# A change to a kernel

A Trainium2 kernel in raw Bass. Each change is traced through the code before it is run; then its result is given, and at the end why.

## The inputs

From the reference program:

~~~python
D_MODEL = 1024
BATCH = 1
SEQ = 1024
DEPTH = 1
RET_HEADS = 4
RET_DK = 128
RET_DV = 256
GLA_HEADS = 4
GLA_DK = 128
GLA_DV = 256
GLA_GATE_RANK = 16
GLA_GATE_NORMALIZER = 16.0
CHUNK = 128
N_BRANCHES = 2
N_EXPERTS = 16
EC_CAPACITY_FACTOR = 2
D_FF = 2816
ROPE_THETA = 10000.0
NORM_EPS = 1e-6
RET_QK = RET_HEADS * RET_DK
RET_V = RET_HEADS * RET_DV
GLA_QK = GLA_HEADS * GLA_DK
GLA_V = GLA_HEADS * GLA_DV
IN_SPLITS = (RET_QK, RET_QK, RET_V, RET_V,
             GLA_QK, GLA_QK, GLA_V, GLA_V, 2 * GLA_GATE_RANK,
             N_BRANCHES * D_MODEL)
D_IN = sum(IN_SPLITS)
kernel_name = 'hybrid_retention_gla_ec_moe_encoder'
_drawn_inputs = setup_inputs
def setup_inputs(seed: int = 0) -> dict:
    key = jax.random.key(seed)
    ks = jax.random.split(key, 24)
    L, D = DEPTH, D_MODEL
    f32 = jnp.float32
    def dense(k, shape, fan_in):
        return jax.random.normal(k, shape, f32) * fan_in ** -0.5
    def gain(k, shape):
        return 1.0 + 0.02 * jax.random.normal(k, shape, f32)
    gamma0 = 1.0 - 2.0 ** (-5.0 - np.arange(RET_HEADS))
    logit0 = jnp.asarray(np.log(gamma0) - np.log1p(-gamma0), f32)
    return {
        'x': jax.random.normal(ks[0], (BATCH, SEQ, D), f32),
        'positions': jnp.broadcast_to(jnp.arange(SEQ, dtype=jnp.int32), (BATCH, SEQ)),
        'norm_mix': gain(ks[1], (L, D)),
        'w_in': dense(ks[2], (L, D, D_IN), D),
        'ret_decay_fwd': logit0 + 0.05 * jax.random.normal(ks[3], (L, RET_HEADS), f32),
        'ret_decay_bwd': logit0 + 0.05 * jax.random.normal(ks[4], (L, RET_HEADS), f32),
        'ret_norm': gain(ks[5], (L, RET_V)),
        'gla_gate_w_fwd': dense(ks[6], (L, GLA_GATE_RANK, GLA_QK), GLA_GATE_RANK),
        'gla_gate_b_fwd': 0.1 * jax.random.normal(ks[7], (L, GLA_QK), f32),
        'gla_gate_w_bwd': dense(ks[8], (L, GLA_GATE_RANK, GLA_QK), GLA_GATE_RANK),
        'gla_gate_b_bwd': 0.1 * jax.random.normal(ks[9], (L, GLA_QK), f32),
        'gla_norm': gain(ks[10], (L, GLA_V)),
        'w_branch_ret': dense(ks[11], (L, RET_V, D), RET_V),
        'w_branch_gla': dense(ks[12], (L, GLA_V, D), GLA_V),
        'w_out': dense(ks[13], (L, D, D), D),
        'norm_ffn': gain(ks[14], (L, D)),
        'w_router': dense(ks[15], (L, D, N_EXPERTS), D),
        'w_gate': dense(ks[16], (L, N_EXPERTS, D, D_FF), D),
        'w_up': dense(ks[17], (L, N_EXPERTS, D, D_FF), D),
        'w_down': dense(ks[18], (L, N_EXPERTS, D_FF, D), D_FF),
        'norm_final': gain(ks[19], (D,)),
    }
def setup_inputs(seed=0):
    import zlib
    import numpy as np
    out = dict(_drawn_inputs(seed))
    spreads = {}
    factors = {'ret_norm': 5.868,
     'gla_gate_b_fwd': 4.179,
     'gla_gate_b_bwd': 4.279,
     'gla_norm': 6.069,
     'norm_ffn': 3.961,
     'norm_final': 2.833}
    for name, (base, spread) in spreads.items():
        noise = np.random.default_rng([zlib.crc32(name.encode()), seed]).standard_normal(out[name].shape)
        drawn = base * np.exp(spread * noise) if base else spread * noise
        out[name] = jnp.asarray(drawn.astype(out[name].dtype))
    for name, factor in factors.items():
        out[name] = (out[name] * factor).astype(out[name].dtype)
    return out
~~~

## The kernel

This version passes the check below. Parts that the changes do not touch are left out, as marked.

~~~python
from contextlib import ExitStack
import numpy as np
import concourse.bass as bass
from concourse import mybir
ALU = mybir.AluOpType
ACT = mybir.ActivationFunctionType
F32 = mybir.dt.float32
F32R = mybir.dt.float32r
I32 = mybir.dt.int32
U32 = mybir.dt.uint32
AX_X = mybir.AxisListType.X
P = 128
SEQ = 1024
D = 1024
NT = SEQ // P
KC = D // P
# ... lines 17 to 23 left out
EPS = 1e-6
QK_SCALE = DK ** -0.5
GATE_NORMALIZER = 16.0
COLS = 256
# ... lines 28 to 38 left out
    half = DK // 2
# ... lines 40 to 56 left out
        self.eng, self.sem, self.base, self.n = eng, sem, 0, 0
# ... lines 58 to 64 left out
    def link(self, ins):
        self.mark(ins)
        self.wait()
def inverse_root(nc, chain, out, root, square, scratch):
    chain.link(nc.vector.reciprocal(out, root))
    chain.link(nc.vector.tensor_tensor(scratch, out, out, ALU.mult))
    chain.link(nc.vector.tensor_tensor(scratch, scratch, square, ALU.mult))
    chain.link(nc.vector.tensor_scalar(scratch, scratch, -0.5, 1.5, ALU.mult, ALU.add))
    chain.link(nc.vector.tensor_tensor(out, out, scratch, ALU.mult))
def product(nc, out, x, w, x_at, w_at, chunks=KC, start=True, stop=True):
    for kc in range(chunks):
        for xi, wi in ((0, 0), (0, 1), (1, 0)):
            last = nc.tensor.matmul(out, x_at(x[xi], kc), w_at(w[wi], kc),
                                    start=start and kc == 0 and (xi, wi) == (0, 0),
                                    stop=stop and kc == chunks - 1 and (xi, wi) == (1, 0))
    return last
def normalize_input(nc, sems, x_in, x, norm_mix, consts, cst, hT):
    with ExitStack() as ctx:
        sb = lambda n, s, d=F32: ctx.enter_context(nc.sbuf_tensor(n, s, d))
        sem = lambda n: sems.enter_context(nc.semaphore(n))
# ... lines 85 to 87 left out
        stat = sb("n1_stat", [P, 5, NT])
        val = sb("n1_val", [P, 2, 4, P])
        tp = [ctx.enter_context(nc.psum_tensor(f"n1_tp{b}", [P, 4, P], F32)) for b in range(2)]
        small_in = sem("n1_small_in")
        squared = sem("n1_squared")
        rooted = sem("n1_rooted")
        meaned = sem("n1_meaned")
        dve_chain = sem("n1_dve_chain")
        normed = sem("n1_normed")
# ... lines 97 to 100 left out
        ident = cst[:, C_IDENT:C_IDENT + P]
        with nc.Block() as block:
            @block.sync
            def _(sp):
                sp.dma_start(x_sb[:, 0, :], x[0, 0:P, :]).then_inc(x_in[0], 16)
                sp.dma_start(cst[:], consts).then_inc(small_in, 16)
                sp.dma_start(gain[:], norm_mix).then_inc(small_in, 16)
                for t in range(1, NT):
                    sp.dma_start(x_sb[:, t, :], x[0, t * P:(t + 1) * P, :]).then_inc(x_in[t], 16)
            @block.scalar
            def _(act):
                def split_high(u):
                    act.wait_ge(scaled, u + 1)
                    t, c0 = u // 2, 4 * (u % 2)
                    nc.scalar.activation(hT[0][:, c0:c0 + 4, t * P:(t + 1) * P], val[:, u % 2],
                                         ACT.Copy).then_inc(high, 1)
                act.wait_ge(small_in, 32)
                for t in range(NT):
                    act.wait_ge(x_in[t], 16)
                    nc.scalar.activation(xn[:, t, :], x_sb[:, t, :], ACT.Square,
                                         accum_out=stat[:, 0, t:t + 1]).then_inc(squared, 1)
                    act.wait_ge(meaned, t + 1)
                    nc.scalar.activation(stat[:, 1, t:t + 1], stat[:, 3, t:t + 1], ACT.Sqrt).then_inc(rooted, 1)
                    for half in range(2) if t else ():
                        split_high(2 * (t - 1) + half)
                for half in range(2):
                    split_high(2 * (NT - 1) + half)
# ... lines 128 to 160 left out
            def _(pe):
                pe.wait_ge(small_in, 32)
                for u in range(2 * NT):
                    t = u // 2
                    pe.wait_ge(normed, t + 1)
                    if u >= 2:
                        pe.wait_ge(scaled, u - 1)
                    for c in range(4):
                        kc = 4 * (u % 2) + c
                        last = nc.tensor.transpose(tp[u % 2][:, c, :], xn[:, t, kc * P:(kc + 1) * P], ident)
                    last.then_inc(transposed, 1)
def heads(nc, sems, branch, w_in, decay, gain_cols, positions, gate_w, gate_b, cst, hT, out_T, gates):
# ... lines 173 to 185 left out
    with ExitStack() as ctx:
        sb = lambda n, s, d=F32: ctx.enter_context(nc.sbuf_tensor(f"{branch}_{n}", s, d))
        sem = lambda n: sems.enter_context(nc.semaphore(f"{branch}_{n}"))
        psum = lambda n, s: ctx.enter_context(nc.psum_tensor(f"{branch}_{n}", s, F32))
        w_raw = sb("w_raw", [P, KC, COLS])
        w_part = [[sb(f"w_part{i}{k}", [P, KC, COLS], F32R) for k in range(2)] for i in range(2)]
# ... lines 192 to 213 left out
        proj = [psum(f"proj{b}", [P, 512]) for b in range(2)]
        work = [psum(f"work{b}", [P, 512]) for b in range(2)]
        out = psum("out", [P, NT, DV])
        w_loaded = sem("w_loaded")
        w_high = sem("w_high")
        w_split = sem("w_split")
        proj_done = sem("proj_done")
        proj_taken = sem("proj_taken")
# ... lines 222 to 228 left out
        rooted = sem("rooted")
# ... lines 230 to 237 left out
        small_in = sem("small_in")
        ident = cst[:, C_IDENT:C_IDENT + P]
# ... lines 240 to 280 left out
        block = ctx.enter_context(nc.Block())
# ... lines 282 to 309 left out
        def _(pool):
            pool.sem_inc(stage_free, 1)
            pool.sem_inc(m_free, 2)
            with pool.Fori(0, HEADS) as h:
                def store_gates(i):
                    pool.wait_ge(proj_taken, 16 * h + proj_unit(DD, i) + 1 + 2)
                    pool.dma_start(gates.rearrange("(t p) n -> p t n", p=P)[
                        :, 2 * i:2 * i + 2, bass.ds(h * COLS + m_out, COLS)], m_stage[:, i % 2]
                        ).then_inc(m_stored, 16)
                    pool.wait_ge(m_stored, 64 * h + 16 * (i + 1))
                    pool.sem_inc(m_free, 1)
                for i in range(4):
                    store_gates(i)
                for i in range(4):
                    wait_taken(pool, h, "flip", i)
                    pool.dma_start(out_T[bass.ds(2 * h + i % 2, 1), :, (i // 2) * 512:(i // 2) * 512 + 512]
                                   .rearrange("a p n -> p (a n)"),
                                   tmp_flat[:, i * 512:(i + 1) * 512]).then_inc(stage_stored, 16)
                pool.wait_ge(stage_stored, 64 * h + 64)
                pool.sem_inc(stage_free, 1)
# ... lines 330 to 463 left out
        def _(dve):
# ... lines 465 to 472 left out
            if ret:
# ... lines 474 to 477 left out
                for h in range(HEADS):
                    chain.link(nc.vector.tensor_scalar(dists[:, h, :], cst[:, C_AHEAD:C_AHEAD + P],
                                                       lt[:, 3, 0, h:h + 1], None, ALU.mult))
                    ins = nc.vector.scalar_tensor_tensor(out=dists[:, h, :], in0=cst[:, C_BEHIND:C_BEHIND + P],
# ... lines 482 to 505 left out
            with dve.Fori(0, HEADS) as h:
# ... lines 507 to 510 left out
                if ret:
# ... lines 512 to 523 left out
                    for k in range(2):
                        ins = nc.vector.tensor_tensor(
# ... lines 526 to 529 left out
                else:
# ... lines 531 to 560 left out
                    for k in range(2):
                        dve.wait_ge(exp_done, 4 * h + 2 + k + 1)
                        nc.vector.tensor_tensor(tmp[:, k, :], tmp[:, k, :], qk_raw[:, 1, :], ALU.mult)
                        ins = nc.vector.tensor_tensor(qw[:, k, :], qw[:, k, :], qk_raw[:, 0, :], ALU.mult)
# ... lines 565 to 568 left out
                for i in range(NT - 1):
                    wait_work(dve, h, "state", i)
                    src = bank("state", i)
# ... lines 572 to 592 left out
                else:
                    for i in range(4):
                        wait_work(dve, h, "score", i)
                        nc.vector.memset(small[:, 3, i:i + 1], 0.0)
                        src = bank("score", i)[:].rearrange("p (n w i) -> p n w i", n=2, w=2)
# ... lines 598 to 623 left out
                dve.wait_ge(rooted, h + 1)
# ... lines 625 to 633 left out
                for half in range(2):
                    dve.wait_ge(out_normed, 2 * h + half + 1)
                    at = slice(4 * half, 4 * half + 4)
# ... lines 637 to 640 left out
        def _(pe):
            ps = lambda h_, u: pe.wait_ge(proj_taken, 16 * h_ + u + 1)
            if not ret:
                pe.wait_ge(small_in, 96)
                for u in range(4):
                    k, half = u // 2, u % 2
# ... lines 647 to 656 left out
            with pe.Fori(0, HEADS) as h:
                def project(tile, i):
                    if i == 0:
                        pe.wait_ge(w_split, 4 * h + tile + 1)
                    pe.wait_ge(proj_taken, 16 * h + proj_unit(tile, i) + 1)
                    w = w_part[tile % 2]
                    if tile == A:
                        c0 = DK * (i // 2)
# ... lines 665 to 670 left out
                    last.then_inc(proj_done, 1)
# ... lines 672 to 677 left out
                if not ret:
                    pe.wait_ge(gate_ready, h + 1)
                    for i in range(4):
                        dst = begin("gate", i)
# ... lines 682 to 690 left out
                if ret:
                    for i in range(4):
                        dst = begin("turn", i)
                        pe.wait_ge(proj_taken, 16 * h + i + 1 + 2)
# ... lines 695 to 697 left out
                else:
                    pe.wait_ge(decay_logs, h + 1)
                    for i in range(4):
                        dst = begin("cum", i)
                        k = i // 2
                        tri = cst[:, (C_UPTO, C_FROM)[k]:(C_UPTO, C_FROM)[k] + P]
                        for n in range(4):
                            c = 4 * (i % 2) + n
                            at = 512 * (2 * (c // 4) + k) + DK * (c % 4)
# ... lines 707 to 711 left out
                if ret:
                    for i in range(2):
                        dst = begin("keys", i)
# ... lines 715 to 721 left out
                else:
# ... lines 723 to 725 left out
                    for i in range(4):
                        dst = begin("keys", i)
                        for n in range(2):
                            for k in range(2):
                                c = 2 * i + n
                                last = nc.tensor.transpose(dst[:, (2 * n + k) * DK:(2 * n + k + 1) * DK],
                                                           tmp[:, k, c * P:(c + 1) * P], ident)
                        last.then_inc(work_done, 1)
                for i in range(NT - 1):
                    dst = begin("state", i)
                    if i == 0:
                        pe.wait_ge(proj_taken, 16 * h + proj_unit(B, 3) + 1 + 2)
                        for j in range(2 if ret else 4):
                            wait_taken(pe, h, "keys", j)
                    for k, c in ((0, i), (1, NT - 1 - i)):
                        last = nc.tensor.matmul(dst[:, k * DV:(k + 1) * DV], kw[:, c, k, :], v_sb[:, c, :],
                                                start=True, stop=True)
                    last.then_inc(work_done, 1)
                if ret:
                    for i in range(2):
                        dst = begin("score", i)
                        for n in range(4):
                            c = slice((4 * i + n) * P, (4 * i + n + 1) * P)
                            last = nc.tensor.matmul(dst[:, n * P:(n + 1) * P], kd[:, 0, c], qd[:, 0, c],
# ... lines 750 to 752 left out
                else:
                    for i in range(4):
                        dst = begin("score", i)
                        for n in range(2):
                            for k in range(2):
                                c = slice((2 * i + n) * P, (2 * i + n + 1) * P)
                                last = nc.tensor.matmul(dst[:, (2 * n + k) * P:(2 * n + k + 1) * P], kd[:, k, c],
                                                        qd[:, k, c], start=True, stop=True)
                        last.then_inc(work_done, 1)
                wait_taken(pe, h, "state", NT - 2)
                for n in range(NT):
                    per_unit = 4 if ret else 2
                    if n % per_unit == 0:
                        wait_taken(pe, h, "score", n // per_unit)
                    c = slice(n * P, (n + 1) * P)
                    terms = [(probs[:, n, :], v_sb[:, n, :])]
                    if n > 0:
                        terms.append((qw[:, 0, c], states[:, 0, n - 1, :]))
                    if n < NT - 1:
                        terms.append((qw[:, 1, c], states[:, 1, n, :]))
                    for j, (x, y) in enumerate(terms):
                        last = nc.tensor.matmul(out[:, n, :], x, y, start=j == 0, stop=j == len(terms) - 1)
                    last.then_inc(out_done, 1)
                for i in range(2, 4):
                    project(DD, i)
                for i in range(4):
                    dst = begin("flip", i)
                    half, e = i // 2, i % 2
                    pe.wait_ge(out_gated, 2 * h + half + 1)
                    for n in range(4):
# ... lines 783 to 802 stand in the diff
        stat = sb("stat", [P, 5, NT])
        logit = sb("logit", [P, NT, EXPERTS])
        peak = sb("peak", [P, 3, NT])
        proj = [psum(f"proj{b}", [P, 512]) for b in range(2)]
        work = [psum(f"work{b}", [P, 4, P]) for b in range(2)]
        logits = psum("logits", [P, NT, EXPERTS])
        turned = [psum(f"turned{b}", [EXPERTS, 4, P]) for b in range(2)]
        w_loaded = sem("w_loaded")
        w_high = sem("w_high")
        w_split = sem("w_split")
        x_loaded = [sem(f"x_loaded{i}") for i in range(2)]
        x_high = sem("x_high")
        x_split = sem("x_split")
        side_in = [sem(f"side_in{i}") for i in range(4)]
# ... lines 817 to 823 stand in the diff
        small_in = sem("small_in")
        squared = sem("squared")
        meaned = sem("meaned")
        rooted = sem("rooted")
        normed = sem("normed")
        h_turned = sem("h_turned")
# ... lines 830 to 988 stand in the diff
            nc.vector.tensor_tensor(logit[:], logits[:], wide(peak[:, 0, :]), ALU.subtract).then_inc(shifted, 1)
            dve.wait_ge(exped, 1)
            chain.link(nc.vector.tensor_reduce(peak[:, 1, :], logit[:], AX_X, ALU.add))
            chain.link(nc.vector.reciprocal(peak[:, 2, :], peak[:, 1, :]))
# ... lines 993 to 1040 stand in the diff
                    last = nc.tensor.transpose(turned[b][:, c, :], logit[:, 4 * b + c, :], ident)
                last.then_inc(aff_turned, 1)
def experts(nc, sems, affinity, cst, x_mid, h_mid, w_gate, w_up, w_down):
    FT = COLS
    TILES = D_FF // FT
    UNITS = 3 * TILES
    RAW, PARTS, AHEAD = 11, 3, 2
    assert UNITS % RAW == 0 and UNITS % PARTS == 0 and D_FF % FT == 0
    order = [("gate", 0), ("up", 0)]
    for i in range(1, TILES):
        order += [("gate", i), ("up", i), ("down", i - 1)]
    order.append(("down", TILES - 1))
    place = {u: k for k, u in enumerate(order)}
    ROUNDS = CAPACITY // 8
    HALVES = (slice(0, KC * FT // 2), slice(KC * FT // 2, KC * FT))
    with ExitStack() as ctx:
        sb = lambda n, s, d=F32: ctx.enter_context(nc.sbuf_tensor(f"e_{n}", s, d))
        sem = lambda n: sems.enter_context(nc.semaphore(f"e_{n}"))
        psum = lambda n, s: ctx.enter_context(nc.psum_tensor(f"e_{n}", s, F32))
        raw = [sb(f"raw{s}", [P, KC * FT]) for s in range(RAW)]
        part = [[sb(f"part{s}{k}", [P, KC * FT], F32R) for k in range(2)] for s in range(PARTS)]
        xg = sb("xg", [P, D])
        xgT = [sb(f"xgT{k}", [P, KC, P], F32R) for k in range(2)]
# ... lines 1064 to 1066 left out
        y_sb = sb("y", [P, D])
        left = [sb(f"left{k}", [EXPERTS, SEQ]) for k in range(2)]
# ... lines 1069 to 1083 left out
        w_high = sem("w_high")
        w_split = sem("w_split")
# ... lines 1086 to 1093 left out
        x_high = sem("x_high")
        x_split = sem("x_split")
# ... lines 1096 to 1104 left out
        ident = cst[:, C_IDENT:C_IDENT + P]
        block = ctx.enter_context(nc.Block())
# ... lines 1107 to 1111 left out
        def _(sp):
            def load(e, k):
                kind, i = order[k]
                if kind == "down":
                    src = w_down[0][bass.ds(e, 1), i * FT:(i + 1) * FT, :].rearrange("e (j p) n -> p (e j) n", p=P)
                    dst = raw[k % RAW][:].rearrange("p (j n) -> p j n", j=2)
                else:
                    w = w_gate if kind == "gate" else w_up
                    src = w[0][bass.ds(e, 1), :, i * FT:(i + 1) * FT].rearrange("e (c p) n -> p (e c) n", p=P)
                    dst = raw[k % RAW][:].rearrange("p (c n) -> p c n", c=KC)
                sp.dma_start(dst, src).then_inc(raw_in[k % RAW], 16)
            for k in range(RAW):
                load(0, k)
            def body(e, last):
                for k in range(UNITS - RAW if last else UNITS):
                    sp.wait_ge(w_split, UNITS * e + k + 1)
                    load(e + (k + RAW) // UNITS, (k + RAW) % UNITS)
            loop(sp, body)
        @block.gpsimd
        def _(pool):
            pool.sem_inc(y_free, 1)
            def carry_wait(at):
                nc.gpsimd.tensor_tensor(pool_idle[:, at:at + 1], cst[:, C_EPS:C_EPS + 1], cst[:, C_EPS:C_EPS + 1],
                                        ALU.add).then_inc(carried, 1)
# ... lines 1136 to 1140 left out
            def body(e, last):
# ... lines 1142 to 1150 left out
                pool.indirect_dma_start(x_mid, bass.IndirectOffsetOnAxis(ap=token_now[:, 0:1], axis=0), y_sb[:], None,
                                        compute_op=ALU.add).then_inc(scattered, 16)
                pool.wait_ge(scattered, 16 * e + 16)
                pool.sem_inc(y_free, 1)
            loop(pool, body)
        @block.scalar
        def _(act):
            act.sem_inc(y_taken, 1)
            def split_high(e, k):
# ... lines 1160 to 1162 left out
                for half in HALVES:
                    nc.scalar.activation(part[k % PARTS][0][:, half], raw[k % RAW][:, half], ACT.Copy
                                         ).then_inc(w_high, 1)
            def x_part(e, u):
                act.wait_ge(x_turned, 2 * e + u + 1)
                nc.scalar.activation(xgT[0][:, 4 * u:4 * u + 4, :], x_turn[u][:], ACT.Copy).then_inc(x_high, 1)
# ... lines 1169 to 1172 left out
            def body(e, last):
                for p in range(UNITS):
                    for i in range(TILES):
# ... lines 1176 to 1178 left out
                        if p == (place["up", i + 1] if i < TILES - 1 else place["down", i]):
                            act.wait_ge(act_turned, TILES * e + i + 1)
                            nc.scalar.activation(actT[0][:], turn[:], ACT.Copy).then_inc(act_high, 1)
# ... lines 1182 to 1198 left out
        def _(dve):
            chain = Chain(dve, dve_chain)
            dve.sem_inc(act_done, 2)
            dve.sem_inc(act_split, 1)
            def split_low(e, k):
                for n, half in enumerate(HALVES):
                    dve.wait_ge(w_high, 2 * UNITS * e + 2 * k + n + 1)
                    ins = nc.vector.tensor_tensor(part[k % PARTS][1][:, half], raw[k % RAW][:, half],
                                                  part[k % PARTS][0][:, half], ALU.subtract)
                ins.then_inc(w_split, 1)
            def x_part(e, u):
                dve.wait_ge(x_high, 2 * e + u + 1)
# ... lines 1211 to 1260 left out
        def _(pe):
# ... lines 1262 to 1266 left out
            def turn_x(e):
                pe.wait_ge(gathered, 16 * e + 16)
                for u in range(2):
                    for c in range(4):
                        kc = 4 * u + c
# ... lines 1272 to 1315 left out
        sb = lambda n, s, d=F32: ctx.enter_context(nc.sbuf_tensor(f"f_{n}", s, d))
        sem = lambda n: sems.enter_context(nc.semaphore(f"f_{n}"))
        x_sb = sb("x", [P, NT, D])
        y_sb = sb("y", [P, NT, D])
        gain_row = sb("gain_row", [P, D])
        stat = sb("stat", [P, 5, NT])
        gain_in = sem("gain_in")
        squared = sem("squared")
        meaned = sem("meaned")
        rooted = sem("rooted")
        normed = sem("normed")
# ... lines 1327 to 1330 left out
            def _(sp):
                for t in range(NT):
                    sp.dma_start(x_sb[:, t, :], x_mid[t * P:(t + 1) * P, :]).then_inc(x_in[t], 16)
                    if t == 0:
                        sp.dma_start(gain_row[:], norm_final.unsqueeze(0).to_broadcast([P, D])).then_inc(gain_in, 16)
                for t in range(NT):
                    sp.wait_ge(normed, t + 1)
                    sp.dma_start(out[0, t * P:(t + 1) * P, :], y_sb[:, t, :]).then_inc(stored, 16)
                sp.wait_ge(stored, 16 * NT)
            @block.scalar
            def _(act):
                for t in range(NT):
                    act.wait_ge(x_in[t], 32)
                    nc.scalar.activation(y_sb[:, t, :], x_sb[:, t, :], ACT.Square,
                                         accum_out=stat[:, 0, t:t + 1]).then_inc(squared, 1)
                    act.wait_ge(meaned, t + 1)
                    nc.scalar.activation(stat[:, 1, t:t + 1], stat[:, 3, t:t + 1], ACT.Sqrt).then_inc(rooted, 1)
            @block.vector
            def _(dve):
                chain = Chain(dve, dve_chain)
                dve.wait_ge(gain_in, 16)
                for t in range(NT):
                    dve.wait_ge(squared, t + 1)
                    nc.vector.tensor_scalar(stat[:, 3, t:t + 1], stat[:, 0, t:t + 1], 1.0 / D, EPS,
                                            ALU.mult, ALU.add).then_inc(meaned, 1)
                    dve.wait_ge(rooted, t + 1)
                    inverse_root(nc, chain, stat[:, 2, t:t + 1], stat[:, 1, t:t + 1],
                                 stat[:, 3, t:t + 1], stat[:, 4, t:t + 1])
                    nc.vector.scalar_tensor_tensor(out=y_sb[:, t, :], in0=x_sb[:, t, :], scalar=stat[:, 2, t:t + 1],
                                                   in1=gain_row[:], op0=ALU.mult, op1=ALU.mult).then_inc(normed, 1)
def build_encoder(nc, x, positions, consts, norm_mix, w_in, decay_fwd, decay_bwd, ret_norm, gate_w_fwd, gate_b_fwd,
                  gate_w_bwd, gate_b_bwd, gla_norm, w_branch_ret, w_branch_gla, w_out, norm_ffn, w_router,
                  w_gate, w_up, w_down, norm_final, out):
    dram = lambda n, s: nc.dram_tensor(n, s, F32, kind="Internal").ap()
    ret_T, gla_T = dram("ret_T", (2 * HEADS, P, SEQ)), dram("gla_T", (2 * HEADS, P, SEQ))
    gates = dram("gates", (SEQ, 2 * D))
    x_mid, h_mid = dram("x_mid", (SEQ, D)), dram("h_mid", (SEQ, D))
    with ExitStack() as sems, nc.sbuf_tensor("cst", [P, N_CONST], F32) as cst:
# ... lines 1369 to 1375 left out
        with nc.sbuf_tensor("affinity", [EXPERTS, SEQ], F32) as affinity:
# ... lines 1377 to 1399 left out
~~~

## The check

Each version is built for the chip and then run in the instruction-level simulator with its race detector on. The run must end, and the outputs must be finite and agree with the reference within bounds. A version can fail by a data race, a semaphore race, a deadlock, NaN or inf, wrong values, a read of memory that it has not written, or a refusal by the build. The simulator fills memory that was never written with NaN and refuses most reads of bytes that still belong to an earlier tile.

## Change 1, to the kernel above

~~~diff
--- before.py
+++ after.py
@@ -783,20 +783,22 @@
                         last = nc.tensor.transpose(dst[:, n * P:(n + 1) * P],
                                                    o_n[:, 4 * half + n, e * P:(e + 1) * P], ident)
                     last.then_inc(work_done, 1)
-def merge_and_route(nc, sems, x, ret_T, gla_T, gates, w_branches, w_out, norm_ffn, w_router, cst, affinity, x_mid, h_mid):
-    PAIRS = D // COLS // 2
+def merge_and_route(nc, sems, x, ret_T, gla_T, gates, w_branches, w_out, norm_ffn, w_router, cst, affinity, x_mid,
+                    h_mid):
+    TILES, BLOCKS, TOK = 12, 4, 2 * P
+    LAST = (3, 7, 11)
     with ExitStack() as ctx:
         sb = lambda n, s, d=F32: ctx.enter_context(nc.sbuf_tensor(f"m_{n}", s, d))
         sem = lambda n: sems.enter_context(nc.semaphore(f"m_{n}"))
         psum = lambda n, s: ctx.enter_context(nc.psum_tensor(f"m_{n}", s, F32))
         w_raw = sb("w_raw", [P, KC, COLS])
         w_part = [[sb(f"w_part{i}{k}", [P, KC, COLS], F32R) for k in range(2)] for i in range(2)]
-        x_raw = sb("x_raw", [P, 2, SEQ])
+        x_raw = sb("x_raw", [P, 2, KC, TOK])
         xT = [sb(f"xT{k}", [P, KC, SEQ], F32R) for k in range(2)]
         merged = sb("merged", [P, NT, D])
         side = sb("side", [P, 4, 2, COLS])
         prod = sb("prod", [P, 2, 2, COLS])
-        h2 = sb("h2", [P, 2, D])
+        h2 = sb("h2", [P, 4, D])
         h2T = sb("h2T", [P, 2, KC, P])
         gain_row = sb("gain_row", [P, D])
         router = sb("router", [P, KC, EXPERTS])
@@ -817,7 +819,6 @@
         proj_done = sem("proj_done")
         proj_taken = sem("proj_taken")
         summed = sem("summed")
-        x_mid_done = sem("x_mid_done")
         merged_T = sem("merged_T")
         m_high = sem("m_high")
         m_low = sem("m_low")
@@ -830,159 +831,179 @@
         h_copied = sem("h_copied")
         logits_done = sem("logits_done")
         x_stored = sem("x_stored")
-        h_stored = sem("h_stored")
+        h_stored = [sem(f"h_stored{i}") for i in range(4)]
         shifted = sem("shifted")
         exped = sem("exped")
         softmaxed = sem("softmaxed")
         aff_turned = sem("aff_turned")
-        aff_done = sem("aff_done")
         dve_chain = sem("dve_chain")
         ident = cst[:, C_IDENT:C_IDENT + P]
         block = ctx.enter_context(nc.Block())
-        tiles = [(phase, g, j) for phase in range(3) for g in range(PAIRS) for j in range(2)]
+        def unit(n, i):
+            return BLOCKS * n + i + 1
         @block.sync
         def _(sp):
-            def load_w(w, c):
-                sp.dma_start(w_raw[:], w[0].rearrange("(c p) n -> p c n", p=P)[:, :, bass.ds(c * COLS, COLS)]
+            def load_w(n):
+                w = (*w_branches, w_out)[n // 4]
+                c = n % 4
+                sp.dma_start(w_raw[:], w[0].rearrange("(c p) n -> p c n", p=P)[:, :, c * COLS:(c + 1) * COLS]
                              ).then_inc(w_loaded, 16)
-            def load_x(n, src):
-                sp.dma_start(x_raw[:, n % 2], src[n % KC]).then_inc(x_loaded[n % 2], 16)
-            for phase, w in enumerate((*w_branches, w_out)):
-                if phase:
-                    sp.wait_ge(w_split, 4 * phase)
-                load_w(w, 0)
-                if phase < 2:
-                    src = (ret_T, gla_T)[phase]
-                    for kc in range(KC):
-                        n = KC * phase + kc
-                        if n >= 2:
-                            sp.wait_ge(x_split, n - 1)
-                        load_x(n, src)
-                if phase == 0:
-                    sp.dma_start(gain_row[:], norm_ffn.to_broadcast([P, D])).then_inc(small_in, 16)
-                    sp.dma_start(router[:], w_router[0].rearrange("(c p) n -> p c n", p=P)).then_inc(small_in, 16)
-                for c in range(1, 4):
-                    sp.wait_ge(w_split, 4 * phase + c)
-                    load_w(w, c)
-            sp.wait_ge(w_split, 12)
-            load_w(w_out, 0)
+            def load_x(b):
+                src = (ret_T, gla_T)[b // BLOCKS].rearrange("k p t -> p k t")
+                if b >= 2:
+                    sp.wait_ge(x_split, b - 1)
+                t0 = (b % BLOCKS) * TOK
+                sp.dma_start(x_raw[:, b % 2], src[:, :, t0:t0 + TOK]).then_inc(x_loaded[b % 2], 16)
+            load_w(0)
+            load_x(0)
+            load_x(1)
+            sp.dma_start(gain_row[:], norm_ffn.to_broadcast([P, D])).then_inc(small_in, 16)
+            sp.dma_start(router[:], w_router[0].rearrange("(c p) n -> p c n", p=P)).then_inc(small_in, 16)
+            for n in range(TILES - 1):
+                sp.wait_ge(w_split, n + 1)
+                load_w(n + 1)
+                if n == 0:
+                    load_x(2)
+                    load_x(3)
+                if n == 1:
+                    load_x(4)
+                    load_x(5)
+                if n == LAST[0]:
+                    load_x(6)
+                    load_x(7)
+            for t in range(NT):
+                if t % 2 == 0:
+                    sp.wait_ge(proj_taken, unit(LAST[2], t // 2))
+                sp.dma_start(x_mid[t * P:(t + 1) * P, :], merged[:, t, :]).then_inc(x_stored, 16)
+                sp.wait_ge(normed, t + 1)
+                sp.dma_start(h_mid[t * P:(t + 1) * P, :], h2[:, t % 4]).then_inc(h_stored[t % 4], 16)
+            sp.wait_ge(x_stored, 16 * NT)
+            for i in range(4):
+                sp.wait_ge(h_stored[i], 16 * (NT // 4))
+        @block.gpsimd
+        def _(pool):
+            for n in range(TILES):
+                for i in range(BLOCKS):
+                    if n:
+                        pool.wait_ge(proj_taken, unit(n - 1, i))
+                    c0 = (n % 4) * COLS + (D if n // 4 == 1 else 0)
+                    src = (gates if n < 8 else x[0]).rearrange("(t p) n -> p t n", p=P)
+                    pool.dma_start(side[:, i], src[:, 2 * i:2 * i + 2, c0:c0 + COLS]).then_inc(side_in[i], 16)
         @block.scalar
         def _(act):
-            act.sem_inc(proj_taken, 4)
-            def split_w(n, at):
+            def split_w(n):
                 act.wait_ge(w_loaded, 16 * (n + 1))
-                nc.scalar.activation(w_part[at][0][:], w_raw[:], ACT.Copy).then_inc(w_high, 1)
-            def load_side(n, phase, c):
-                for i in range(4):
-                    act.wait_ge(proj_taken, 4 * n + i + 1)
-                    src = (gates if phase < 2 else x[0]).rearrange("(t p) n -> p t n", p=P)
-                    act.dma_start(side[:, i], src[:, 2 * i:2 * i + 2,
-                                                  bass.ds(c * COLS + (D if phase == 1 else 0), COLS)]
-                                  ).then_inc(side_in[i], 16)
-            split_w(0, 0)
-            for phase in range(3):
-                if phase < 2:
-                    for kc in range(KC):
-                        n = KC * phase + kc
-                        act.wait_ge(x_loaded[n % 2], 16 * (n // 2 + 1))
-                        if phase == 1 and kc == 0:
-                            act.wait_ge(proj_done, 16)
-                        nc.scalar.activation(xT[0][:, kc, :], x_raw[:, n % 2], ACT.Copy).then_inc(x_high, 1)
-                else:
-                    for u in range(2 * NT):
-                        act.wait_ge(merged_T, u + 1)
-                        t, c0 = u // 2, 4 * (u % 2)
-                        nc.scalar.activation(xT[0][:, c0:c0 + 4, t * P:(t + 1) * P], work[u % 2][:], ACT.Copy
-                                             ).then_inc(m_high, 1)
-                with act.Fori(0, PAIRS) as g:
-                    for j in range(2):
-                        n = 2 * g + (4 * phase + j)
-                        load_side(n, phase, 2 * g + j)
-                        act.wait_ge(proj_done, 4 * n + 1)
-                        split_w(n + 1, (j + 1) % 2)
-            for t in range(NT):
-                act.wait_ge(x_mid_done, 1)
-                if t >= 2:
-                    act.wait_ge(h_stored, 16 * (t - 1))
-                    act.wait_ge(h_turned, 2 * (t - 1))
-                nc.scalar.activation(h2[:, t % 2], merged[:, t, :], ACT.Square,
-                                     accum_out=stat[:, 0, t:t + 1]).then_inc(squared, 1)
-                act.wait_ge(meaned, t + 1)
-                nc.scalar.activation(stat[:, 1, t:t + 1], stat[:, 3, t:t + 1], ACT.Sqrt).then_inc(rooted, 1)
-                for half in range(2):
-                    u = 2 * t + half
-                    act.wait_ge(h_turned, u + 1)
-                    nc.scalar.activation(h2T[:, t % 2, 4 * half:4 * half + 4, :], work[u % 2][:], ACT.Copy
+                nc.scalar.activation(w_part[n % 2][0][:], w_raw[:], ACT.Copy).then_inc(w_high, 1)
+            def split_x(b):
+                act.wait_ge(x_loaded[b % 2], 16 * (b // 2 + 1))
+                t0 = (b % BLOCKS) * TOK
+                nc.scalar.activation(xT[0][:, :, t0:t0 + TOK], x_raw[:, b % 2], ACT.Copy).then_inc(x_high, 1)
+            def split_merged(b):
+                for f in range(4 * b, 4 * b + 4):
+                    act.wait_ge(merged_T, f + 1)
+                    t, c0 = f // 2, 4 * (f % 2)
+                    nc.scalar.activation(xT[0][:, c0:c0 + 4, t * P:(t + 1) * P], work[f % 2][:], ACT.Copy
+                                         ).then_inc(m_high, 1)
+            def mean_squares(b):
+                act.wait_ge(proj_taken, unit(LAST[2], b))
+                for t in (2 * b, 2 * b + 1):
+                    if t >= 4:
+                        act.wait_ge(h_stored[t % 4], 16 * (t // 4))
+                        act.wait_ge(h_turned, 2 * (t - 3))
+                    nc.scalar.activation(h2[:, t % 4], merged[:, t, :], ACT.Square,
+                                         accum_out=stat[:, 0, t:t + 1]).then_inc(squared, 1)
+                act.wait_ge(meaned, b + 1)
+                nc.scalar.activation(stat[:, 1, 2 * b:2 * b + 2], stat[:, 3, 2 * b:2 * b + 2], ACT.Sqrt
+                                     ).then_inc(rooted, 1)
+            def copy_h(b):
+                for f in range(4 * b, 4 * b + 4):
+                    t, half = f // 2, f % 2
+                    act.wait_ge(h_turned, f + 1)
+                    if t >= 2 and half == 0:
+                        act.wait_ge(logits_done, t - 1)
+                    nc.scalar.activation(h2T[:, t % 2, 4 * half:4 * half + 4, :], work[f % 2][:], ACT.Copy
                                          ).then_inc(h_copied, 1)
+            split_w(0)
+            for b in range(BLOCKS):
+                split_x(b)
+            for n in range(TILES):
+                for i in range(BLOCKS):
+                    act.wait_ge(proj_done, unit(n, i))
+                    if n == LAST[0]:
+                        split_x(BLOCKS + i)
+                    if n == LAST[1] and i:
+                        split_merged(i - 1)
+                    if n == LAST[1] + 1 and i == 0:
+                        split_merged(BLOCKS - 1)
+                    if i == 0 and n + 1 < TILES:
+                        split_w(n + 1)
+                    if n == LAST[2]:
+                        mean_squares(i)
+                        if i:
+                            copy_h(i - 1)
+            copy_h(BLOCKS - 1)
             act.wait_ge(shifted, 1)
             nc.scalar.activation(logit[:], logit[:], ACT.Exp).then_inc(exped, 1)
             for b in range(2):
                 act.wait_ge(aff_turned, b + 1)
                 nc.scalar.activation(affinity[:, 512 * b:512 * b + 512].rearrange("e (t p) -> e t p", p=P),
-                                     turned[b][:], ACT.Copy).then_inc(aff_done, 1)
-        @block.gpsimd
-        def _(pool):
-            for t in range(NT):
-                if t == 0:
-                    pool.wait_ge(x_mid_done, 1)
-                pool.dma_start(x_mid[t * P:(t + 1) * P, :], merged[:, t, :]).then_inc(x_stored, 16)
-                pool.wait_ge(normed, t + 1)
-                pool.dma_start(h_mid[t * P:(t + 1) * P, :], h2[:, t % 2]).then_inc(h_stored, 16)
-                pool.wait_ge(h_stored, 16 * (t + 1))
-            pool.wait_ge(x_stored, 16 * NT)
+                                     turned[b][:], ACT.Copy)
         @block.vector
         def _(dve):
             chain = Chain(dve, dve_chain)
-            def split_w(n, at):
+            def split_w(n):
                 dve.wait_ge(w_high, n + 1)
-                nc.vector.tensor_tensor(w_part[at][1][:], w_raw[:], w_part[at][0][:], ALU.subtract
+                nc.vector.tensor_tensor(w_part[n % 2][1][:], w_raw[:], w_part[n % 2][0][:], ALU.subtract
                                         ).then_inc(w_split, 1)
-            split_w(0, 0)
-            for phase in range(3):
-                if phase < 2:
-                    for kc in range(KC):
-                        n = KC * phase + kc
-                        dve.wait_ge(x_high, n + 1)
-                        nc.vector.tensor_tensor(xT[1][:, kc, :], x_raw[:, n % 2], xT[0][:, kc, :], ALU.subtract
-                                                ).then_inc(x_split, 1)
+            def split_x(b):
+                dve.wait_ge(x_high, b + 1)
+                at = (slice(None), slice(None), slice((b % BLOCKS) * TOK, (b % BLOCKS + 1) * TOK))
+                nc.vector.tensor_tensor(xT[1][at], x_raw[:, b % 2], xT[0][at], ALU.subtract).then_inc(x_split, 1)
+            def split_merged(b):
+                for f in range(4 * b, 4 * b + 4):
+                    dve.wait_ge(m_high, f + 1)
+                    at = (slice(None), slice(4 * (f % 2), 4 * (f % 2) + 4), slice(f // 2 * P, (f // 2 + 1) * P))
+                    nc.vector.tensor_tensor(xT[1][at], work[f % 2][:], xT[0][at], ALU.subtract).then_inc(m_low, 1)
+            def take(n, i):
+                dve.wait_ge(proj_done, unit(n, i))
+                dve.wait_ge(side_in[i], 16 * (n + 1))
+                dst = merged[:, 2 * i:2 * i + 2, (n % 4) * COLS:(n % 4 + 1) * COLS]
+                src = proj[i % 2][:].rearrange("p (t n) -> p t n", t=2)
+                if n // 4 == 0:
+                    nc.vector.tensor_tensor(dst, src, side[:, i], ALU.mult).then_inc(proj_taken, 1)
+                elif n // 4 == 1:
+                    nc.vector.tensor_tensor(prod[:, i % 2], src, side[:, i], ALU.mult).then_inc(proj_taken, 1)
+                    dve.wait_ge(proj_taken, unit(n, i))
+                    nc.vector.tensor_tensor(dst, dst, prod[:, i % 2], ALU.add).then_inc(summed, 1)
                 else:
-                    for u in range(2 * NT):
-                        dve.wait_ge(m_high, u + 1)
-                        at = (slice(None), slice(4 * (u % 2), 4 * (u % 2) + 4), slice(u // 2 * P, (u // 2 + 1) * P))
-                        nc.vector.tensor_tensor(xT[1][at], work[u % 2][:], xT[0][at], ALU.subtract
-                                                ).then_inc(m_low, 1)
-                with dve.Fori(0, PAIRS) as g:
-                    for j in range(2):
-                        n = 2 * g + (4 * phase + j)
-                        for i in range(4):
-                            dve.wait_ge(proj_done, 4 * n + i + 1)
-                            dve.wait_ge(side_in[i], 16 * n + 16)
-                            dst = merged[:, 2 * i:2 * i + 2, bass.ds((2 * g + j) * COLS, COLS)]
-                            src = proj[i % 2][:].rearrange("p (t n) -> p t n", t=2)
-                            if phase == 0:
-                                nc.vector.tensor_tensor(dst, src, side[:, i], ALU.mult).then_inc(proj_taken, 1)
-                            elif phase == 1:
-                                nc.vector.tensor_tensor(prod[:, i % 2], src, side[:, i], ALU.mult
-                                                        ).then_inc(proj_taken, 1)
-                                dve.wait_ge(proj_taken, 4 + 4 * n + i + 1)
-                                nc.vector.tensor_tensor(dst, dst, prod[:, i % 2], ALU.add).then_inc(summed, 1)
-                            else:
-                                nc.vector.tensor_tensor(dst, src, side[:, i], ALU.add).then_inc(proj_taken, 1)
-                            if i == 0:
-                                split_w(n + 1, (j + 1) % 2)
-            chain.link(nc.vector.memset(peak[:], 0.0))
-            dve.wait_ge(proj_taken, 4 + 48)
-            dve.sem_inc(x_mid_done, 1)
+                    nc.vector.tensor_tensor(dst, src, side[:, i], ALU.add).then_inc(proj_taken, 1)
+            def norm(b):
+                at = slice(2 * b, 2 * b + 2)
+                dve.wait_ge(squared, 2 * b + 2)
+                nc.vector.tensor_scalar(stat[:, 3, at], stat[:, 0, at], 1.0 / D, EPS, ALU.mult, ALU.add
+                                        ).then_inc(meaned, 1)
+                dve.wait_ge(rooted, b + 1)
+                inverse_root(nc, chain, stat[:, 2, at], stat[:, 1, at], stat[:, 3, at], stat[:, 4, at])
+                for t in (2 * b, 2 * b + 1):
+                    nc.vector.scalar_tensor_tensor(out=h2[:, t % 4], in0=merged[:, t, :], scalar=stat[:, 2, t:t + 1],
+                                                   in1=gain_row[:], op0=ALU.mult, op1=ALU.mult).then_inc(normed, 1)
+            split_w(0)
+            for b in range(BLOCKS):
+                split_x(b)
             dve.wait_ge(small_in, 32)
-            for t in range(NT):
-                dve.wait_ge(squared, t + 1)
-                nc.vector.tensor_scalar(stat[:, 3, t:t + 1], stat[:, 0, t:t + 1], 1.0 / D, EPS,
-                                        ALU.mult, ALU.add).then_inc(meaned, 1)
-                dve.wait_ge(rooted, t + 1)
-                inverse_root(nc, chain, stat[:, 2, t:t + 1], stat[:, 1, t:t + 1],
-                             stat[:, 3, t:t + 1], stat[:, 4, t:t + 1])
-                nc.vector.scalar_tensor_tensor(out=h2[:, t % 2], in0=merged[:, t, :], scalar=stat[:, 2, t:t + 1],
-                                               in1=gain_row[:], op0=ALU.mult, op1=ALU.mult).then_inc(normed, 1)
+            for n in range(TILES):
+                for i in range(BLOCKS):
+                    take(n, i)
+                    if n == LAST[0]:
+                        split_x(BLOCKS + i)
+                    if n == LAST[1] and i:
+                        split_merged(i - 1)
+                    if n == LAST[1] + 1 and i == 0:
+                        split_merged(BLOCKS - 1)
+                    if i == 0 and n + 1 < TILES:
+                        split_w(n + 1)
+                    if n == LAST[2]:
+                        norm(i)
             dve.wait_ge(logits_done, NT)
             wide = lambda a: a.unsqueeze(2).to_broadcast([P, NT, EXPERTS])
             chain.link(nc.vector.tensor_reduce(peak[:, 0, :], logits[:], AX_X, ALU.max))
@@ -993,48 +1014,55 @@
             nc.vector.tensor_tensor(logit[:], logit[:], wide(peak[:, 2, :]), ALU.mult).then_inc(softmaxed, 1)
         @block.tensor
         def _(pe):
-            for phase in range(3):
-                if phase == 2:
-                    pe.wait_ge(summed, 16)
-                    for u in range(2 * NT):
-                        if u >= 2:
-                            pe.wait_ge(m_low, u - 1)
-                        for c in range(4):
-                            kc = 4 * (u % 2) + c
-                            last = nc.tensor.transpose(work[u % 2][:, c, :],
-                                                       merged[:, u // 2, kc * P:(kc + 1) * P], ident)
-                        last.then_inc(merged_T, 1)
-                    pe.wait_ge(m_low, 2 * NT)
-                else:
-                    pe.wait_ge(x_split, KC * (phase + 1))
-                with pe.Fori(0, PAIRS) as g:
-                    for j in range(2):
-                        n = 2 * g + (4 * phase + j)
-                        pe.wait_ge(w_split, n + 1)
-                        for i in range(4):
-                            pe.wait_ge(proj_taken, 4 * n + i + 3)
-                            for t in range(2 * i, 2 * i + 2):
-                                last = product(nc, proj[i % 2][:, (t % 2) * COLS:(t % 2) * COLS + COLS], xT, w_part[j],
-                                               lambda a, kc: a[:, kc, t * P:(t + 1) * P], lambda a, kc: a[:, kc, :])
-                            last.then_inc(proj_done, 1)
-            pe.wait_ge(small_in, 32)
-            for t in range(NT + 1):
-                if t < NT:
+            def turn_merged(b):
+                pe.wait_ge(summed, 4 * 3 + b + 1)
+                for f in range(4 * b, 4 * b + 4):
+                    if f >= 2:
+                        pe.wait_ge(m_low, f - 1)
+                    for c in range(4):
+                        kc = 4 * (f % 2) + c
+                        last = nc.tensor.transpose(work[f % 2][:, c, :], merged[:, f // 2, kc * P:(kc + 1) * P], ident)
+                    last.then_inc(merged_T, 1)
+            def turn_h(b):
+                for f in range(4 * b, 4 * b + 4):
+                    t, half = f // 2, f % 2
                     pe.wait_ge(normed, t + 1)
-                    for half in range(2):
-                        u = 2 * t + half
-                        if u >= 2:
-                            pe.wait_ge(h_copied, u - 1)
-                        for c in range(4):
-                            kc = 4 * half + c
-                            last = nc.tensor.transpose(work[u % 2][:, c, :], h2[:, t % 2, kc * P:(kc + 1) * P], ident)
-                        last.then_inc(h_turned, 1)
-                if t:
-                    pe.wait_ge(h_copied, 2 * t)
-                    for kc in range(KC):
-                        last = nc.tensor.matmul(logits[:, t - 1, :], h2T[:, (t - 1) % 2, kc, :], router[:, kc, :],
-                                                start=kc == 0, stop=kc == KC - 1)
-                    last.then_inc(logits_done, 1)
+                    if f >= 2:
+                        pe.wait_ge(h_copied, f - 1)
+                    for c in range(4):
+                        kc = 4 * half + c
+                        last = nc.tensor.transpose(work[f % 2][:, c, :], h2[:, t % 4, kc * P:(kc + 1) * P], ident)
+                    last.then_inc(h_turned, 1)
+                    if half:
+                        route(t)
+            def route(t):
+                pe.wait_ge(h_copied, 2 * t + 2)
+                for kc in range(KC):
+                    last = nc.tensor.matmul(logits[:, t, :], h2T[:, t % 2, kc, :], router[:, kc, :],
+                                            start=kc == 0, stop=kc == KC - 1)
+                last.then_inc(logits_done, 1)
+            for n in range(TILES):
+                for i in range(BLOCKS):
+                    if n % 4 == 0 and n < 8:
+                        pe.wait_ge(x_split, n + i + 1)
+                    if n == 8:
+                        pe.wait_ge(m_low, 4 * i + 4)
+                    pe.wait_ge(w_split, n + 1)
+                    if 4 * n + i >= 2:
+                        pe.wait_ge(proj_taken, 4 * n + i - 1)
+                    for t in range(2 * i, 2 * i + 2):
+                        last = product(nc, proj[i % 2][:, (t % 2) * COLS:(t % 2) * COLS + COLS], xT, w_part[n % 2],
+                                       lambda a, kc: a[:, kc, t * P:(t + 1) * P], lambda a, kc: a[:, kc, :])
+                    last.then_inc(proj_done, 1)
+                    if n == LAST[1] and i:
+                        turn_merged(i - 1)
+                    if n == 8 and i == 0:
+                        turn_merged(BLOCKS - 1)
+                    if n == LAST[2] and i:
+                        if i == 1:
+                            pe.wait_ge(small_in, 32)
+                        turn_h(i - 1)
+            turn_h(BLOCKS - 1)
             pe.wait_ge(softmaxed, 1)
             for b in range(2):
                 for c in range(4):
~~~

### Trace

1. Hunks in order.
- Signature: `PAIRS` goes; `TILES, BLOCKS, TOK = 12, 4, 256` and `LAST = (3, 7, 11)` arrive. `x_raw` becomes [P,2,8,256], `h2` becomes [P,4,D].
- Semaphores: `x_mid_done` and `aff_done` go; `h_stored` becomes four; `proj_taken` loses its initial 4.
- sync: weight and x loads unrolled, x by token block; it also takes the x_mid and h_mid stores.
- gpsimd: now loads `side`.
- scalar and vector: straight-line loops, with x splits, merged splits and norms interleaved; `memset(peak)` goes.
- tensor: `turn_merged`, `turn_h`, `route` interleaved with products.

2. Space. w_raw 8 KiB, w_part 32, x_raw 16, xT 64, merged 32, side 8, prod 4, h2 16, h2T 8, gain_row 4: 192 KiB. router, logit, stat and peak add about 1.3 KiB, affinity 4. That is about 197.3 KiB plus `cst`, against about 208. `N_CONST` is left out; the visible 128-wide names cost 0.5 KiB each, so about twenty would be needed to overflow. The total cannot be closed exactly. PSUM stays at proj 2, work 2, logits 1, turned 2: seven banks. Semaphores grow by one net.

3. Shapes. `src[:, :, t0:t0 + TOK]` from "k p t -> p k t" is [128,8,256], matching `x_raw[:, b % 2]`. Side source [128,2,256] matches `side[:, i]`; c0 for n=7 is 768+1024=1792, ending at 2048 = 2D. For n=8, c0=0 in x. Every gpsimd instruction here is a DMA between DRAM and SBUF, with no cast, so it is legal.

4. x_raw ring. Load b waits `x_split, b - 1`, so splits 0..b-2 are done: slot b%2 is free and its previous DMA has landed. b=4 waits 3; the scalar side waits x_loaded[0] >= 48, which is loads 0, 2, 4. b=7 waits 6. Two DMAs never share one x_loaded semaphore in flight.

5. Can sync stall weights behind x loads? At n=3 it waits w_split 4 (made at n=2), issues load_w(4), then load_x(6) waits x_split 5. Scalar at (3,0) waits proj_done 13, runs split_x(4) from load 4 issued at n=1, then split_w(4) from the already issued load. Vector runs take(3,0), split_x(4), split_w(4) in the same order. load_x(7) waits x_split 6, met at (3,1). Sync then reaches w_split 5, already made. No cycle. At n=0, load_x(2) and load_x(3) need x_split 1 and 2, made by the opening splits; their loads 0 and 1 precede the loop.

6. xT overwrites. split_x(4+i) follows proj_done unit(3,i)=13+i, which is raised by the last matmul of block i, tile 3; TensorE matmuls complete in program order, so readers of that block are finished. Tensor at (4,i) waits x_split 5+i, exactly split 4+i. At (0,i) it waits i+1.

7. Weights. split_w(n+1) writes w_part[(n+1)%2] after proj_done unit(n,0), so tile n-1 is complete. w_raw is reloaded only after w_split n+1. The last load is load_w(11), at n=10; split_w(11) waits 192 = 16*12. Tensor tile n waits w_split n+1.

8. proj banks without the initial 4. Unit u=4n+i uses bank i%2 and waits proj_taken u-1 for u>=2. u=2 waits 1, meaning unit 0 was taken; u=47 waits 46, meaning unit 45. Bank and parity agree. Pool waits unit(n-1,i), raised by the operation that reads side[i], then reloads; take waits 16*(n+1) on that slot's semaphore. Each semaphore has one DMA in flight.

9. merged in phase 1. The add waits proj_taken unit(n,i), which covers the product and the older `dst` writer. Does prod[i%2] get overwritten while the add reads? The next writer is two units later on the same in-order engine; before it the vector side waits for unit u+1's multiply, issued after the add on a strict FIFO. That ordering closes it.

10. turn_merged. At (7,1), block 0 waits summed 13, i.e. (7,0). f=2 waits m_low 1. Scalar reaches split_merged(0) after proj_done(7,1), vector after take(7,1), for which proj_done 30 was raised before the transposes. f=8 waits m_low 7, in split_merged(1). Product (8,0) waits m_low 4 and proj_taken 31, take(7,2): available. turn_merged(3) waits summed 16 and, for f=12, m_low 11. Product (8,3) waits m_low 16, from split_merged(3) at (8,0). No circular wait. xT block b is overwritten after proj_done(7,b+1), or (8,0) for b=3.

11. Does take(8,i) overwrite merged before its transposes? take(8,0) waits proj_done 33, behind turn_merged(0..2) on TensorE. take(8,3) follows proj_done 36, behind turn_merged(3). Safe. work[f%2]: vector reads after m_high, and the next write waits m_low f-1; scalar's neighbouring f uses the other bank.

12. Last tile. (11,0): scalar waits proj_taken 45, squares t=0,1; vector norm(0) waits squared 2, raises meaned 1, waits rooted 1. (11,1): mean_squares(1), then copy_h(0), while tensor has turn_h(0) after product (11,1). f=0,1 use work free since m_low 16; route(0) waits h_copied 2. At (11,2): product waits proj_taken 45; mean_squares(2), t=4, waits h_stored[0] 16 and h_turned 2, t=5 waits 4, both h_turned counts from turn_h(0), already passed. (11,3): t=7 waits h_turned 8, from turn_h(1), which sits before product (11,3) and needs only copy_h(1), issued at (11,2). The tail turn_h(3) and copy_h(3) pair up.

13. Reuse of h2T: copy at t=2 waits logits_done 1, which is route(0). t=7 waits 6, route(5). h2 slot t%4 needs h_turned 2(t-4)+2 = 2(t-3), as written. Vector's h2 write follows `squared`, so it inherits scalar's waits.

14. Stores. sync waits proj_taken 45 for t=0, 48 for t=6, all four column tiles in. h_mid waits normed t+1. The second store on h_stored[0] follows normed 5, which follows the first landing. Final waits are 32 each and 128 on x_stored.

15. Norm operands. stat[:,3,at] is re-read by inverse_root after rooted, ordered through meaned. merged read in norm is ordered through squared. gain_row follows small_in 32; router follows the wait at i=1.

16. Removed memset: rows 0, 1 and 2 of `peak` are each written by printed lines before reading. Removed aff_done: no printed line waits for it, so affinity already relied on the block's end; how that end drains is not printed, and the Trainium skill does not say. logits groups in one bank run one after another, so each start clears only bits of finished groups.

17. Weighing. Nothing fails in the counts followed. The remaining doubts are `N_CONST` in the space sum and the unmarked affinity copy at block end. The riskiest new access is scalar and vector writing block b of xT while TensorE runs tile 7; `act.wait_ge(proj_done, unit(n, i))` closes it, with split i-1. The forecast is that the version will pass.

Verdict before the run: it passes the check (chance of passing: 88 in 100).

### Result

The version passed the check.

## Why change 1 passed

A near version failed with a semaphore race:

~~~text
SemaphoreRace: Activation (I-4072) waits for semaphore $203 m_h_stored >= 16, which can be met by SP (I-3810) (incremented it to 16) and also by SP (I-3820) (incremented it to 64): on hardware the wait may pass after either.
~~~

From that version to this one:

~~~diff
--- before.py
+++ after.py
@@ -832,10 +832,9 @@
         logits_done = sem("logits_done")
         x_stored = sem("x_stored")
-        h_stored = sem("h_stored")
+        h_stored = [sem(f"h_stored{i}") for i in range(4)]
         shifted = sem("shifted")
         exped = sem("exped")
         softmaxed = sem("softmaxed")
         aff_turned = sem("aff_turned")
-        aff_done = sem("aff_done")
         dve_chain = sem("dve_chain")
         ident = cst[:, C_IDENT:C_IDENT + P]
@@ -878,7 +877,8 @@
                 sp.dma_start(x_mid[t * P:(t + 1) * P, :], merged[:, t, :]).then_inc(x_stored, 16)
                 sp.wait_ge(normed, t + 1)
-                sp.dma_start(h_mid[t * P:(t + 1) * P, :], h2[:, t % 4]).then_inc(h_stored, 16)
+                sp.dma_start(h_mid[t * P:(t + 1) * P, :], h2[:, t % 4]).then_inc(h_stored[t % 4], 16)
             sp.wait_ge(x_stored, 16 * NT)
-            sp.wait_ge(h_stored, 16 * NT)
+            for i in range(4):
+                sp.wait_ge(h_stored[i], 16 * (NT // 4))
         @block.gpsimd
         def _(pool):
@@ -909,5 +909,5 @@
                 for t in (2 * b, 2 * b + 1):
                     if t >= 4:
-                        act.wait_ge(h_stored, 16 * (t - 3))
+                        act.wait_ge(h_stored[t % 4], 16 * (t // 4))
                         act.wait_ge(h_turned, 2 * (t - 3))
                     nc.scalar.activation(h2[:, t % 4], merged[:, t, :], ACT.Square,
@@ -948,5 +948,5 @@
                 act.wait_ge(aff_turned, b + 1)
                 nc.scalar.activation(affinity[:, 512 * b:512 * b + 512].rearrange("e (t p) -> e t p", p=P),
-                                     turned[b][:], ACT.Copy).then_inc(aff_done, 1)
+                                     turned[b][:], ACT.Copy)
         @block.vector
         def _(dve):
~~~

The version most easily breaks where four `h_mid` stores are in flight while ScalarE reuses an `h2` slot. SP issues the stores for t=0 to 3 after `normed` 1 to 4 without waiting for earlier stores to land.

In the near version all of them raised one `h_stored`, and t=4 waited `h_stored >= 16`. The message says SP (I-3810), reaching 16, or SP (I-3820), reaching 64, could meet that wait. These are likely the stores of t=0 and t=3. The DMA engines page states the rule: DMAs are not completed in queue order, and in-flight DMAs sharing a semaphore need one per slot. Slot 0 could therefore be overwritten while its store still reads it.

Here `.then_inc(h_stored[t % 4], 16)` and `act.wait_ge(h_stored[t % 4], 16 * (t // 4))` tie the wait to its slot: t=4 to 7 each wait 16 on their own semaphore. The next store on `h_stored[0]` follows `normed` 5, which follows the t=4 Square, which waited for the first store. Two never overlap on one semaphore. The older kernel was protected by `pool.wait_ge(h_stored, 16 * (t + 1))` after each store. The chip effect is not run.

The trace in hindsight. The forecast was right. Step 14 decided it: the second store on `h_stored[0]` follows `normed` 5, hence the first landing. Step 12 is false in "needs only copy_h(1)": `turn_h(1)` also waits `normed` 3 and 4, and its f=4 waits `h_copied` 3. Those waits are met by `norm(1)` and `copy_h(0)`, at (11,1), so its conclusion stands. Step 17 ranked the `xT` overwrite highest, though the near version failed at the store semaphores. Steps 2 and 16 rested on what is not printed (`N_CONST`, how the block's end drains). The pass settles that the build accepts the space and that the checker accepts the missing `aff_done`; the latter is not settled for the chip.

To carry over. When a change lets several DMA stores fly before a buffer slot is reused on a wait for only some of them, check that each slot has its own completion semaphore and that its next store's increment is ordered after the wait on the previous one or after the previous one's increments.
